# A change to a kernel

A Trainium2 kernel in Tile for eight cores. Each change is traced through the code before it is run; then its result is given, and at the end why.

## The inputs

From the reference program:

~~~python
D_MODEL = 2048
BATCH = 1
SEQ = 512
DEPTH = 1
CHUNK = 64
W_A = D_MODEL // 2
W_B = D_MODEL // 2
D_MIX = W_A + W_B
H_A = 8
D_K = W_A // H_A
D_V = W_A // H_A
CONV_WIDTH = 31
N_IN = 4 * W_A + 3 * W_B
EPS = 1e-6
LB_FLOOR = 1e-30
kernel_name = "hgrn2_conformer_hybrid_trunk"
_drawn_inputs = setup_float32
def setup_float32(seed: int = 0) -> dict:
    key = jax.random.key(0)
    ks = jax.random.split(key, 12)
    f32 = jnp.float32
    x = jax.random.normal(ks[0], (BATCH, SEQ, D_MODEL), f32)
    pre_norm_g = 1.0 + 0.05 * jax.random.normal(ks[1], (DEPTH, D_MODEL), f32)
    post_norm_g = 1.0 + 0.05 * jax.random.normal(ks[2], (DEPTH, D_MODEL), f32)
    w_in = jax.random.normal(ks[3], (DEPTH, D_MODEL, N_IN), f32) * D_MODEL ** -0.5
    lb_logits = 0.5 * jax.random.normal(ks[4], (DEPTH, W_A), f32)
    hg_norm_g = 1.0 + 0.05 * jax.random.normal(ks[5], (DEPTH, D_V), f32)
    dw_kernel = jax.random.normal(ks[6], (DEPTH, CONV_WIDTH, W_B), f32) * CONV_WIDTH ** -0.5
    dw_bias = 0.02 * jax.random.normal(ks[7], (DEPTH, W_B), f32)
    conv_ln_g = 1.0 + 0.05 * jax.random.normal(ks[8], (DEPTH, W_B), f32)
    conv_ln_b = 0.02 * jax.random.normal(ks[9], (DEPTH, W_B), f32)
    w_out = jax.random.normal(ks[10], (DEPTH, D_MIX, D_MODEL), f32) * D_MIX ** -0.5
    return {"x": x, "pre_norm_g": pre_norm_g, "post_norm_g": post_norm_g, "w_in": w_in,
            "lb_logits": lb_logits, "hg_norm_g": hg_norm_g, "dw_kernel": dw_kernel,
            "dw_bias": dw_bias, "conv_ln_g": conv_ln_g, "conv_ln_b": conv_ln_b, "w_out": w_out}
def setup_float32(seed=0):
    import zlib
    import numpy as np
    out = dict(_drawn_inputs(seed))
    spreads = {}
    factors = {'dw_bias': 3.836, 'conv_ln_g': 2.777, 'conv_ln_b': 7.651}
    for name, (base, spread) in spreads.items():
        noise = np.random.default_rng([zlib.crc32(name.encode()), seed]).standard_normal(out[name].shape)
        drawn = base * np.exp(spread * noise) if base else spread * noise
        out[name] = __import__('jax').numpy.asarray(drawn.astype(out[name].dtype))
    for name, factor in factors.items():
        out[name] = (out[name] * factor).astype(out[name].dtype)
    return out
def setup_inputs():
    return {k: jnp.asarray(v).astype(jnp.bfloat16) for k, v in setup_float32(0).items()}
~~~

## The kernel

This version passes the check below.

~~~python
import numpy as np
import ml_dtypes
import concourse.bass as bass
import concourse.tile as tile
from concourse import mybir
F32 = mybir.dt.float32
BF = mybir.dt.bfloat16
U16 = mybir.dt.uint16
ALU = mybir.AluOpType
ACT = mybir.ActivationFunctionType
AX = mybir.AxisListType
P = 128
T = 512
D = 2048
KT = D // P
NTT = T // P
DS = D // 8
TAPS = 31
EPS = 1e-6
LB_FLOOR = 1e-30
LEVELS = [1, 2, 4, 8, 16, 32, 64]
GROUPS = [list(range(8))]
G_Q, G_F, G_V, G_GA, G_U, G_UG, G_GB = range(7)
R_LB, R_HG, R_DB, R_LG, R_LBI, R_DW, R_ALL = 16, 17, 18, 19, 20, 21, 52
def input_shard_spec():
    ax = ("core_a", "core_b", "hbm")
    return {
        "lb_logits": (None, ax),
        "dw_kernel": (None, None, ax),
        "dw_bias": (None, ax),
        "conv_ln_g": (None, ax),
        "conv_ln_b": (None, ax),
        "post_norm_g": (None, ax),
        "w_out": (None, None, ax),
    }
C_MASK, C_ONE2, C_ALL = 0, 448, 456
def _const_tables():
    s = np.arange(P)[:, None]
    ident = np.eye(P, dtype=np.float32)
    masks = []
    for m in LEVELS:
        nb = P // (2 * m)
        t = np.concatenate([np.arange(j * 2 * m + m, j * 2 * m + 2 * m) for j in range(nb)])[None, :]
        masks.append(((s // (2 * m)) == (t // (2 * m))) & ((s % (2 * m)) < m))
    masks = np.concatenate(masks, axis=1).astype(np.float32)
    one2 = np.zeros((P, 8), np.float32)
    one2[:, 0] = 1.0
    one2[:, 3] = 1.0
    one2[:, 4] = 1.0 / P
    cb = np.concatenate([masks, one2], axis=1).astype(ml_dtypes.bfloat16)
    sel = np.zeros((16, 2), np.float32)
    sel[0::2, 0] = 1.0 / 1024
    sel[1::2, 1] = 1.0 / 1024
    return ident.astype(ml_dtypes.bfloat16), cb, sel
def kernel(tc: tile.TileContext, ins: dict, outs: list) -> None:
    nc = tc.nc
    out = outs[0]
    x = ins["x"][0]
    w_in = ins["w_in"][0]
    w_out = ins["w_out"][0]
    pid = nc.partition_id()
    id_np, cb_np, sel_np = _const_tables()
    id_d = nc.inline_tensor(id_np, name="idtab")
    cb_d = nc.inline_tensor(cb_np, name="cbtab")
    sel_d = nc.inline_tensor(sel_np, name="seltab")
    from contextlib import ExitStack
    with ExitStack() as es:
        const = es.enter_context(tc.sbuf_pool(name="const", bufs=1))
        big = es.enter_context(tc.sbuf_pool(name="big", bufs=1))
        wk = es.enter_context(tc.sbuf_pool(name="wk", bufs=2))
        pp = es.enter_context(tc.psum_pool(name="pp", bufs=1))
        pt = es.enter_context(tc.psum_pool(name="pt", bufs=3))
        py = es.enter_context(tc.psum_pool(name="py", bufs=4))
        nc.scalar.preload_act_table_set("sigmoid_and_others")
        xt = [big.tile([P, D], BF, name=f"x{i}") for i in range(NTT)]
        wg = {g: big.tile([P, KT, P], BF, name=f"w{g}") for g in range(7)}
        wo = big.tile([P, KT, DS], BF, name="wo")
        def load_x(i):
            nc.sync.dma_start(out=xt[i][:], in_=x[i * P:(i + 1) * P, :])
        def load_w(g):
            nc.sync.dma_start(
                out=wg[g][:],
                in_=w_in[:, bass.ds(pid * P + g * 1024, P)].rearrange("(k p) n -> p k n", p=P))
        ident_t = const.tile([P, P], BF, name="ident")
        ident = ident_t[:]
        vec = const.tile([R_ALL, P], BF, name="vec")
        cb = const.tile([P, C_ALL], BF, name="cb")
        sel = const.tile([16, 2], F32, name="sel")
        gpost = const.tile([P, DS], BF, name="gpost")
        nc.scalar.dma_start(out=ident, in_=id_d[:, :])
        nc.gpsimd.dma_start(out=vec[0:16, :], in_=ins["pre_norm_g"].rearrange("a (k p) -> (a k) p", p=P))
        load_x(0)
        nc.scalar.dma_start(out=vec[R_LB:R_LB + 1, :], in_=ins["lb_logits"][:, :])
        nc.scalar.dma_start(out=vec[R_DW:R_DW + TAPS, :], in_=ins["dw_kernel"][0])
        nc.gpsimd.dma_start(out=vec[R_HG:R_HG + 1, :], in_=ins["hg_norm_g"][:, :])
        nc.gpsimd.dma_start(out=vec[R_DB:R_DB + 1, :], in_=ins["dw_bias"][:, :])
        nc.gpsimd.dma_start(out=vec[R_LG:R_LG + 1, :], in_=ins["conv_ln_g"][:, :])
        nc.gpsimd.dma_start(out=vec[R_LBI:R_LBI + 1, :], in_=ins["conv_ln_b"][:, :])
        load_x(1)
        load_w(G_F)
        load_x(2)
        load_x(3)
        for g in (G_Q, G_UG, G_U, G_V, G_GA, G_GB):
            load_w(g)
            if g == G_Q:
                nc.sync.dma_start(out=cb[:], in_=cb_d[:, :])
        nc.sync.dma_start(out=wo[:], in_=w_out.rearrange("(k p) n -> p k n", p=P))
        nc.sync.dma_start(out=sel[:], in_=sel_d[:, :])
        nc.sync.dma_start(out=gpost[:], in_=ins["post_norm_g"][:, :].to_broadcast([P, DS]))
        negh = const.tile([P, 4], F32, name="negh")
        nc.gpsimd.memset(negh[:], -0.5)
        euler = const.tile([P, 1], F32, name="euler")
        nc.gpsimd.memset(euler[:], float(np.e))
        ones = const.tile([P, P], BF, name="ones")
        nc.gpsimd.memset(ones[:], 1.0)
        apad = big.tile([P, T + TAPS - 1], BF, name="apad")
        nc.gpsimd.memset(apad[:, 0:TAPS - 1], 0.0)
        kbs = []
        for li in range(7):
            kb = big.tile([P, T], BF, name=f"kb{li}")
            nc.gpsimd.memset(kb[:], 0.0)
            kbs.append(kb)
        shall = big.tile([16, T], F32, name="shall")
        mxa = [big.tile([P, 8, 256], BF, name=f"mxa{h}") for h in range(2)]
        mxb = [big.tile([P, 8, 256], BF, name=f"mxb{h}") for h in range(2)]
        fin = [big.tile([P, 8, DS // 2 + 1], F32, name=f"fin{i}") for i in range(NTT)]
        cc = es.enter_context(tc.collective(
            replica_groups=GROUPS, shared_outs=[t[:] for t in [shall] + mxa + mxb + fin], sems=9))
        sem_i = [0]
        def gather(dst, src, pattern):
            s_ = cc.sems[sem_i[0]]
            sem_i[0] += 1
            inc = cc.remote_dma_broadcast_einops(dst[:], src, remote_sem=s_, repeat=pattern)
            cc.wait_inc(s_, inc, acquire=[dst[:]])
        vps = pt.tile([P, R_ALL], BF, name="vps", tag="pt")
        nc.tensor.transpose(vps[:], vec[:], ident_t[0:R_ALL, 0:R_ALL])
        vt = const.tile([P, R_ALL], F32, name="vt")
        nc.vector.tensor_copy(vt[:], vps[:])
        lbt = const.tile([P, 6], F32, name="lbt")
        lg = vt[:, R_LB:R_LB + 1]
        oml = lbt[:, 4:5]
        lbf = lbt[:, 5:6]
        def lower_bound():
            nc.vector.tensor_tensor(out=lbt[:, 0:1], in0=lg, in1=lg, op=ALU.max)
            nc.vector.tensor_tensor(out=lbt[:, 0:1], in0=lg, in1=lbt[:, 0:1], op=ALU.subtract)
            nc.gpsimd.tensor_tensor(out=lbt[:, 1:2], in0=euler[:], in1=lbt[:, 0:1], op=ALU.pow)
            nc.vector.reciprocal(lbt[:, 2:3], lbt[:, 1:2])
            nc.vector.tensor_tensor(out=lbt[:, 1:2], in0=lbt[:, 1:2], in1=lbt[:, 2:3], op=ALU.mult)
            nc.vector.tensor_tensor(out=lbt[:, 3:4], in0=lbt[:, 1:2], in1=lbt[:, 1:2], op=ALU.subtract)
            nc.vector.tensor_scalar(oml, lbt[:, 3:4], -1.0, 1.0, ALU.mult, ALU.add)
            nc.vector.tensor_scalar(lbf, lbt[:, 3:4], LB_FLOOR, None, ALU.max)
        hT = big.tile([P, KT, T], BF, name="hT")
        def transposed(i):
            st = wk.tile([P, 4], F32, name="st", bufs=4)
            ja = wk.tile([P, 1024], BF, name="ja")
            jb = wk.tile([P, 1024], BF, name="jb")
            nc.scalar.activation(ja[:], xt[i][:, 0:1024], ACT.Square, accum_out=st[:, 0:1])
            nc.vector.scalar_tensor_tensor(
                jb[:], xt[i][:, 1024:2048], 1.0, xt[i][:, 1024:2048], ALU.mult, ALU.mult,
                accum_out=st[:, 1:2])
            nc.vector.tensor_tensor(out=st[:, 2:3], in0=st[:, 0:1], in1=st[:, 1:2], op=ALU.add)
            nc.vector.tensor_scalar(st[:, 2:3], st[:, 2:3], 1.0 / D, EPS, ALU.mult, ALU.add)
            nc.gpsimd.tensor_tensor(out=st[:, 3:4], in0=st[:, 2:3], in1=negh[:, 0:1], op=ALU.pow)
            dg = wk.tile([P, P], BF, name="dg")
            nc.vector.tensor_scalar(dg[:], ident, st[:, 3:4], None, ALU.mult)
            for kk in range(0, KT, 4):
                ps = pt.tile([P, 4, P], F32, name="tp", tag="pt")
                for k in range(4):
                    nc.tensor.matmul(ps[:, k, :], lhsT=xt[i][:, (kk + k) * P:(kk + k + 1) * P], rhs=dg[:],
                                     start=True, stop=True)
                if (kk // 4) % 2 == 0:
                    nc.vector.tensor_tensor(
                        out=hT[:, kk:kk + 4, i * P:(i + 1) * P], in0=ps[:],
                        in1=vt[:, kk:kk + 4].unsqueeze(2).to_broadcast([P, 4, P]), op=ALU.mult)
                else:
                    for k in range(4):
                        nc.scalar.mul(hT[:, kk + k, i * P:(i + 1) * P], ps[:, k, :], vt[:, kk + k:kk + k + 1])
        def project(g):
            ps = (py.tile([P, T], F32, name="pj", tag="py") if g == G_UG
                  else pp.tile([P, T], F32, name="pj", tag="pp"))
            for k in range(KT):
                nc.tensor.matmul(ps[:], lhsT=wg[g][:, k, :], rhs=hT[:, k, :], start=(k == 0), stop=(k == KT - 1))
            return ps
        fps = py.tile([P, T], F32, name="fps", tag="py")
        def project_f(i):
            sl = slice(i * P, (i + 1) * P)
            for k in range(KT):
                nc.tensor.matmul(fps[:, sl], lhsT=wg[G_F][:, k, :], rhs=hT[:, k, sl],
                                 start=(k == 0), stop=(k == KT - 1))
        transposed(0)
        transposed(1)
        lower_bound()
        project_f(0)
        project_f(1)
        transposed(2)
        project_f(2)
        transposed(3)
        project_f(3)
        diag = big.tile([P, TAPS, P], BF, name="diag")
        def taps(lo, hi):
            for k in range(lo, min(hi, TAPS)):
                nc.gpsimd.tensor_scalar(diag[:, k, :], ident, vt[:, R_DW + k:R_DW + k + 1], None, ALU.mult)
        ps = fps
        sf = wk.tile([P, T], F32, name="sf", bufs=1)
        snf = wk.tile([P, T], F32, name="snf", bufs=1)
        nc.scalar.activation(snf[:], ps[:], ACT.Sigmoid, scale=-1.0)
        nc.scalar.activation(sf[:], ps[:], ACT.Sigmoid)
        Km = wk.tile([P, T], F32, name="Km", bufs=1)
        nc.vector.tensor_scalar(Km[:], snf[:], oml, None, ALU.mult)
        f = wk.tile([P, T], F32, name="f", bufs=1)
        nc.vector.tensor_scalar(f[:], sf[:], oml, lbf, ALU.mult, ALU.add)
        k0 = wk.tile([P, T], BF, name="k0", bufs=1)
        nc.gpsimd.tensor_copy(k0[:], Km[:])
        tots = [f]
        for li, m in enumerate(LEVELS):
            nb = T // (2 * m)
            tv = tots[-1][:].rearrange("p (b two) -> p b two", two=2)
            kv = Km[:].rearrange("p (b two m) -> p b two m", two=2, m=m)
            kbv = kbs[li][:].rearrange("p (b two m) -> p b two m", two=2, m=m)
            nc.gpsimd.tensor_copy(kbv[:, :, 0, :], kv[:, :, 0, :])
            nc.vector.tensor_tensor(out=kv[:, :, 0, :], in0=kv[:, :, 0, :],
                                    in1=tv[:, :, 1:2].to_broadcast([P, nb, m]), op=ALU.mult)
            ntot = wk.tile([P, nb], F32, name=f"tot{li}", bufs=1)
            nc.vector.tensor_tensor(out=ntot[:], in0=tv[:, :, 0], in1=tv[:, :, 1], op=ALU.mult)
            tots.append(ntot)
            taps(li * 5, li * 5 + 5)
        tot = tots[-1]
        kf = wk.tile([P, T], BF, name="kf", bufs=1)
        nc.gpsimd.tensor_copy(kf[:], Km[:])
        ps = project(G_Q)
        qs = wk.tile([P, T], F32, name="qs", bufs=1)
        nc.scalar.mul(qs[:], ps[:], float(P) ** -0.5)
        q0 = wk.tile([P, T], BF, name="q0", bufs=1)
        nc.scalar.copy(q0[:], qs[:])
        Qm = wk.tile([P, T], F32, name="Qm", bufs=1)
        nc.vector.tensor_tensor(out=Qm[:], in0=qs[:], in1=f[:], op=ALU.mult)
        qbs = []
        for li, m in enumerate(LEVELS):
            nb = T // (2 * m)
            qv = Qm[:].rearrange("p (b two m) -> p b two m", two=2, m=m)
            tv = tots[li][:].rearrange("p (b two) -> p b two", two=2)
            qb = wk.tile([P, T // 2], BF, name=f"qb{li}", bufs=1)
            nc.scalar.copy(qb[:].rearrange("p (b m) -> p b m", m=m), qv[:, :, 1, :])
            nc.vector.tensor_tensor(out=qv[:, :, 1, :], in0=qv[:, :, 1, :],
                                    in1=tv[:, :, 0:1].to_broadcast([P, nb, m]), op=ALU.mult)
            qbs.append(qb)
        qf = wk.tile([P, T], BF, name="qf", bufs=1)
        nc.scalar.copy(qf[:], Qm[:])
        ps = project(G_UG)
        sug = wk.tile([P, T], F32, name="sug", bufs=1)
        nc.scalar.activation(sug[:], ps[:], ACT.Sigmoid)
        ps = project(G_U)
        nc.vector.tensor_tensor(out=apad[:, TAPS - 1:], in0=ps[:], in1=sug[:], op=ALU.mult)
        S = big.tile([P, T], BF, name="S")
        dps = pt.tile([P, NTT, P], F32, name="dps", tag="pt")
        for c in range(NTT):
            nc.tensor.matmul(dps[:, c, :], lhsT=k0[:, c * P:(c + 1) * P], rhs=q0[:, c * P:(c + 1) * P],
                             start=True, stop=True)
        nc.vector.tensor_tensor(out=S[:].rearrange("p (c t) -> p c t", c=NTT), in0=dps[:],
                                in1=ident.unsqueeze(1).to_broadcast([P, NTT, P]), op=ALU.mult)
        for li, m in enumerate(LEVELS):
            lps = pt.tile([P, NTT, 64], F32, name="lps", tag="pt")
            for c in range(NTT):
                nc.tensor.matmul(lps[:, c, :], lhsT=kbs[li][:, c * P:(c + 1) * P],
                                 rhs=qbs[li][:, c * 64:(c + 1) * 64], start=True, stop=True)
            sv = S[:].rearrange("p (c b two m) -> p c b two m", c=NTT, two=2, m=m)
            mk = cb[:, C_MASK + li * 64:C_MASK + (li + 1) * 64].bitcast(U16)
            mk = mk.rearrange("p (b m) -> p b m", m=m)
            for c in range(NTT):
                nc.vector.copy_predicated(sv[:, c, :, 1, :], mk,
                                          lps[:, c, :].rearrange("p (b m) -> p b m", m=m))
        vps4 = py.tile([P, NTT, P], F32, name="vps4", tag="py")
        for i in range(NTT):
            for k in range(KT):
                nc.tensor.matmul(vps4[:, i, :], lhsT=hT[:, k, i * P:(i + 1) * P], rhs=wg[G_V][:, k, :],
                                 start=(k == 0), stop=(k == KT - 1))
        vsb = big.tile([P, NTT, P], BF, name="vsb")
        nc.scalar.copy(vsb[:], vps4[:])
        kn_ps = pt.tile([P, 3, P], BF, name="kn_ps", tag="pt")
        for c in range(3):
            nc.tensor.transpose(kn_ps[:, c, :], kf[:, c * P:(c + 1) * P], ident)
        kn = wk.tile([P, 3, P], BF, name="kn", bufs=1)
        nc.scalar.copy(kn[:], kn_ps[:])
        ups = pt.tile([P, 3, P], F32, name="ups", tag="pt")
        for c in range(3):
            nc.tensor.matmul(ups[:, c, :], lhsT=kn[:, c, :], rhs=vsb[:, c, :], start=True, stop=True)
        st1 = wk.tile([P, 3, P], F32, name="st1", bufs=1)
        stb = wk.tile([P, 3, P], BF, name="stb", bufs=1)
        nc.vector.tensor_copy(st1[:, 0, :], ups[:, 0, :])
        nc.vector.scalar_tensor_tensor(st1[:, 1, :], st1[:, 0, :], tot[:, 1:2], ups[:, 1, :], ALU.mult, ALU.add)
        nc.vector.scalar_tensor_tensor(st1[:, 2, :], st1[:, 1, :], tot[:, 2:3], ups[:, 2, :], ALU.mult, ALU.add)
        nc.gpsimd.tensor_copy(stb[:], st1[:])
        ops = py.tile([P, T], F32, name="ops", tag="py")
        for c in range(NTT):
            sl = slice(c * P, (c + 1) * P)
            nc.tensor.matmul(ops[:, sl], lhsT=vsb[:, c, :], rhs=S[:, sl], start=True, stop=(c == 0))
            if c:
                nc.tensor.matmul(ops[:, sl], lhsT=stb[:, c - 1, :], rhs=qf[:, sl], start=False, stop=True)
        ps = project(G_GA)
        sga = wk.tile([P, T], F32, name="sga", bufs=1)
        nc.scalar.activation(sga[:], ps[:], ACT.Sigmoid)
        nc.vector.scalar_tensor_tensor(sga[:], ps[:], vt[:, R_HG:R_HG + 1], sga[:], ALU.mult, ALU.mult)
        osq = wk.tile([P, T], BF, name="osq", bufs=1)
        nc.scalar.activation(osq[:], ops[:], ACT.Square)
        onum = wk.tile([P, T], F32, name="onum", bufs=1)
        nc.vector.tensor_tensor(out=onum[:], in0=ops[:], in1=sga[:], op=ALU.mult)
        oms = pt.tile([P, NTT], F32, name="oms", tag="pt")
        for i in range(NTT):
            nc.tensor.matmul(oms[:, i:i + 1], lhsT=osq[:, i * P:(i + 1) * P], rhs=cb[:, C_ONE2 + 4:C_ONE2 + 5],
                             start=True, stop=True)
        orr = wk.tile([P, 2 * NTT], F32, name="orr", bufs=1)
        nc.vector.tensor_scalar(orr[:, 0:4], oms[:], EPS, None, ALU.add)
        nc.gpsimd.tensor_tensor(out=orr[:, 4:8], in0=orr[:, 0:4], in1=negh[:], op=ALU.pow)
        odg = wk.tile([P, NTT, P], BF, name="odg", bufs=1)
        rbc = pt.tile([P, T], F32, name="rbc", tag="pt")
        for i in range(NTT):
            nc.vector.tensor_scalar(odg[:, i, :], ident, orr[:, 4 + i:5 + i], None, ALU.mult)
            nc.tensor.matmul(rbc[:, i * P:(i + 1) * P], lhsT=ones[:], rhs=odg[:, i, :], start=True, stop=True)
        mixa = [big.tile([P, 256], BF, name=f"mixa{h}") for h in range(2)]
        for h in range(2):
            nc.vector.tensor_tensor(out=mixa[h][:], in0=onum[:, h * 256:(h + 1) * 256],
                                    in1=rbc[:, h * 256:(h + 1) * 256], op=ALU.mult)
        cps = py.tile([P, T], F32, name="cps", tag="py")
        for k in range(TAPS):
            nc.tensor.matmul(cps[:], lhsT=diag[:, k, :], rhs=apad[:, k:k + T], start=(k == 0), stop=(k == TAPS - 1))
        yb = big.tile([P, T], BF, name="yb")
        ysq = wk.tile([P, T], BF, name="ysq", bufs=1)
        nc.scalar.activation(yb[:], cps[:], ACT.Identity, bias=vt[:, R_DB:R_DB + 1])
        nc.scalar.activation(ysq[:], cps[:], ACT.Square, bias=vt[:, R_DB:R_DB + 1])
        sps = pt.tile([2, T], F32, name="sps", tag="pt")
        nc.tensor.matmul(sps[:], lhsT=cb[:, C_ONE2:C_ONE2 + 2], rhs=yb[:], start=True, stop=False)
        nc.tensor.matmul(sps[:], lhsT=cb[:, C_ONE2 + 2:C_ONE2 + 4], rhs=ysq[:], start=False, stop=True)
        shl = big.tile([2, T], F32, name="shl")
        nc.vector.tensor_copy(shl[:], sps[:])
        for h in range(2):
            gather(mxa[h], mixa[h][:], "R p f -> S p R f")
        gather(shall, shl[:], "R p f -> S (R p) f")
        ps = project(G_GB)
        sgb = wk.tile([P, T], F32, name="sgb", bufs=1)
        nc.scalar.activation(sgb[:], ps[:], ACT.Sigmoid)
        nc.vector.tensor_tensor(out=sgb[:], in0=ps[:], in1=sgb[:], op=ALU.mult)
        yps = [py.tile([P, DS], F32, name=f"yps{i}", tag="py") for i in range(NTT)]
        def y_half(i, src, o):
            for k in range(8):
                nc.tensor.matmul(yps[i][:], lhsT=src[i // 2][:, k, (i % 2) * P:(i % 2 + 1) * P],
                                 rhs=wo[:, o + k, :], start=(o + k == 0), stop=(o + k == 15))
        for i in range(NTT):
            y_half(i, mxa, 0)
        lst = pt.tile([P, NTT, 2], F32, name="lst", tag="pt")
        for i in range(NTT):
            nc.tensor.matmul(lst[:, i, :], lhsT=shall[:, i * P:(i + 1) * P], rhs=sel[:], start=True, stop=True)
        lv = wk.tile([P, 6, NTT], F32, name="lv", bufs=1)
        nc.vector.tensor_copy(lv[:, 0:2, :].rearrange("p a b -> p b a"), lst[:])
        nc.vector.tensor_tensor(out=lv[:, 2, :], in0=lv[:, 0, :], in1=lv[:, 0, :], op=ALU.mult)
        nc.vector.tensor_tensor(out=lv[:, 2, :], in0=lv[:, 1, :], in1=lv[:, 2, :], op=ALU.subtract)
        nc.vector.tensor_scalar(lv[:, 2, :], lv[:, 2, :], 0.0, EPS, ALU.max, ALU.add)
        nc.gpsimd.tensor_tensor(out=lv[:, 3, :], in0=lv[:, 2, :], in1=negh[:], op=ALU.pow)
        nc.vector.tensor_tensor(out=lv[:, 4, :], in0=lv[:, 0, :], in1=lv[:, 3, :], op=ALU.mult)
        ldg = wk.tile([P, 2, NTT, P], BF, name="ldg", bufs=1)
        lr = pt.tile([P, T], F32, name="lr", tag="pt")
        lm = pt.tile([P, T], F32, name="lm", tag="pt")
        for i in range(NTT):
            nc.vector.tensor_scalar(ldg[:, 0, i, :], ident, lv[:, 3, i:i + 1], None, ALU.mult)
            nc.tensor.matmul(lr[:, i * P:(i + 1) * P], lhsT=ones[:], rhs=ldg[:, 0, i, :], start=True, stop=True)
            nc.vector.tensor_scalar(ldg[:, 1, i, :], ident, lv[:, 4, i:i + 1], None, ALU.mult)
            nc.tensor.matmul(lm[:, i * P:(i + 1) * P], lhsT=ones[:], rhs=ldg[:, 1, i, :], start=True, stop=True)
        yn = wk.tile([P, T], F32, name="yn", bufs=1)
        sy = wk.tile([P, T], F32, name="sy", bufs=1)
        mixb = [big.tile([P, 256], BF, name=f"mixb{h}") for h in range(2)]
        for h in range(2):
            sl = slice(h * 256, (h + 1) * 256)
            nc.vector.tensor_tensor(out=yn[:, sl], in0=yb[:, sl], in1=lr[:, sl], op=ALU.mult)
            nc.vector.tensor_tensor(out=yn[:, sl], in0=yn[:, sl], in1=lm[:, sl], op=ALU.subtract)
            nc.scalar.activation(sy[:, sl], yn[:, sl], ACT.Sigmoid, scale=vt[:, R_LG:R_LG + 1],
                                 bias=vt[:, R_LBI:R_LBI + 1])
            nc.vector.tensor_scalar(yn[:, sl], yn[:, sl], vt[:, R_LG:R_LG + 1], vt[:, R_LBI:R_LBI + 1],
                                    ALU.mult, ALU.add)
            nc.vector.tensor_tensor(out=yn[:, sl], in0=yn[:, sl], in1=sgb[:, sl], op=ALU.mult)
            nc.vector.tensor_tensor(out=mixb[h][:], in0=yn[:, sl], in1=sy[:, sl], op=ALU.mult)
            gather(mxb[h], mixb[h][:], "R p f -> S p R f")
        for i in range(NTT):
            y_half(i, mxb, 8)
            yv = yps[i][:]
            ys = big.tile([P, DS // 2 + 1], F32, name=f"ys{i}")
            jq = wk.tile([P, DS], BF, name="jq")
            nc.scalar.activation(jq[:], yv, ACT.Square, accum_out=ys[:, DS // 2:])
            nc.vector.tensor_tensor(out=ys[:, 0:DS // 2].bitcast(BF), in0=yv, in1=gpost[:], op=ALU.mult)
            gather(fin[i], ys[:], "R p f -> S p R f")
            ss = wk.tile([P, 4], F32, name="ss", bufs=4)
            nc.vector.tensor_reduce(ss[:, 0:1], fin[i][:, :, DS // 2],
                                    axis=AX.X, op=ALU.add)
            nc.vector.tensor_scalar(ss[:, 1:2], ss[:, 0:1], 1.0 / D, EPS, ALU.mult, ALU.add)
            nc.gpsimd.tensor_tensor(out=ss[:, 2:3], in0=ss[:, 1:2], in1=negh[:, 0:1], op=ALU.pow)
            fo = big.tile([P, 8, DS], BF, name=f"fo{i}")
            xv = xt[i][:].rearrange("p (r n) -> p r n", r=8)
            nc.scalar.mul(fo[:, 4:8, :], fin[i][:, 4:8, 0:DS // 2].bitcast(BF), ss[:, 2:3])
            nc.vector.scalar_tensor_tensor(fo[:, 0:4, :], fin[i][:, 0:4, 0:DS // 2].bitcast(BF), ss[:, 2:3], xv[:, 0:4, :],
                                           ALU.mult, ALU.add)
            nc.gpsimd.tensor_tensor(out=fo[:, 4:6, :], in0=fo[:, 4:6, :], in1=xv[:, 4:6, :], op=ALU.add)
            nc.vector.tensor_tensor(out=fo[:, 6:8, :], in0=fo[:, 6:8, :], in1=xv[:, 6:8, :], op=ALU.add)
            nc.sync.dma_start(out=out[0, i * P:(i + 1) * P, :], in_=fo[:].rearrange("p r n -> p (r n)"))
~~~

## The check

Each version is built for the chip and then run in the instruction-level simulator with its race detector on. The run must end, and the outputs must be finite and agree with the reference within bounds. A version can fail by a data race, a semaphore race, a deadlock, NaN or inf, wrong values, a read of memory that it has not written, or a refusal by the build. The simulator fills memory that was never written with NaN and refuses most reads of bytes that still belong to an earlier tile. Tile gives a tile its slot at its first write; tiles of one tag take their slots in the order in which the code first writes them, while other ready work may be reordered; a deadlock over slots is found when the kernel is built. The race detector takes semaphore waits and drains, with what follows from them, as order. Queue order serves between TensorE's matmuls and transposes, except in the row-tile case below; on another engine it does not order a compute instruction's write after an earlier compute instruction's read, whatever the distance. It also counts as data races, when nothing orders them, two engines on one PSUM bank and 32-partition quadrant, reads included; two matmuls from different row tiles of one tiling mode into one bank and quadrant; and two Pool instructions in which different Q7 cores both read or both write the same 16 partitions, the cores being counted from each operand's start partition. A wait on an engine's compute instruction covers its earlier compute instructions. Most reads of SBUF or PSUM bytes last written under another tensor's name are refused, padding included.

## Change 1, to the kernel above

~~~diff
--- before.py
+++ after.py
@@ -21,7 +21,9 @@
 LEVELS = [1, 2, 4, 8, 16, 32, 64]
 GROUPS = [list(range(8))]
 G_Q, G_F, G_V, G_GA, G_U, G_UG, G_GB = range(7)
-R_LB, R_HG, R_DB, R_LG, R_LBI, R_DW, R_ALL = 16, 17, 18, 19, 20, 21, 52
+R_LB, R_HG, R_DB, R_LG, R_LBI, R_DW, R_ALL = 0, 1, 2, 3, 4, 5, 36
+NTB = 8
+AW = T + 4 * (NTB - 1)
 def input_shard_spec():
     ax = ("core_a", "core_b", "hbm")
     return {
@@ -33,7 +35,7 @@
         "post_norm_g": (None, ax),
         "w_out": (None, None, ax),
     }
-C_MASK, C_ONE2, C_ALL = 0, 448, 456
+C_MASK, C_ONE2, C_I4, C_ALL = 0, 448, 456, 488
 def _const_tables():
     s = np.arange(P)[:, None]
     ident = np.eye(P, dtype=np.float32)
@@ -47,7 +49,8 @@
     one2[:, 0] = 1.0
     one2[:, 3] = 1.0
     one2[:, 4] = 1.0 / P
-    cb = np.concatenate([masks, one2], axis=1).astype(ml_dtypes.bfloat16)
+    i4 = np.tile(np.eye(32, dtype=np.float32), (4, 1))
+    cb = np.concatenate([masks, one2, i4], axis=1).astype(ml_dtypes.bfloat16)
     sel = np.zeros((16, 2), np.float32)
     sel[0::2, 0] = 1.0 / 1024
     sel[1::2, 1] = 1.0 / 1024
@@ -83,20 +86,21 @@
                 in_=w_in[:, bass.ds(pid * P + g * 1024, P)].rearrange("(k p) n -> p k n", p=P))
         ident_t = const.tile([P, P], BF, name="ident")
         ident = ident_t[:]
+        gvec = const.tile([16, P], BF, name="gvec")
         vec = const.tile([R_ALL, P], BF, name="vec")
         cb = const.tile([P, C_ALL], BF, name="cb")
         sel = const.tile([16, 2], F32, name="sel")
         gpost = const.tile([P, DS], BF, name="gpost")
+        load_x(0)
+        nc.scalar.dma_start(out=gvec[:], in_=ins["pre_norm_g"].rearrange("a (k p) -> (a k) p", p=P))
         nc.scalar.dma_start(out=ident, in_=id_d[:, :])
-        nc.gpsimd.dma_start(out=vec[0:16, :], in_=ins["pre_norm_g"].rearrange("a (k p) -> (a k) p", p=P))
-        load_x(0)
-        nc.scalar.dma_start(out=vec[R_LB:R_LB + 1, :], in_=ins["lb_logits"][:, :])
+        nc.gpsimd.dma_start(out=vec[R_LB:R_LB + 1, :], in_=ins["lb_logits"][:, :])
         nc.scalar.dma_start(out=vec[R_DW:R_DW + TAPS, :], in_=ins["dw_kernel"][0])
+        load_x(1)
         nc.gpsimd.dma_start(out=vec[R_HG:R_HG + 1, :], in_=ins["hg_norm_g"][:, :])
         nc.gpsimd.dma_start(out=vec[R_DB:R_DB + 1, :], in_=ins["dw_bias"][:, :])
         nc.gpsimd.dma_start(out=vec[R_LG:R_LG + 1, :], in_=ins["conv_ln_g"][:, :])
         nc.gpsimd.dma_start(out=vec[R_LBI:R_LBI + 1, :], in_=ins["conv_ln_b"][:, :])
-        load_x(1)
         load_w(G_F)
         load_x(2)
         load_x(3)
@@ -107,19 +111,17 @@
         nc.sync.dma_start(out=wo[:], in_=w_out.rearrange("(k p) n -> p k n", p=P))
         nc.sync.dma_start(out=sel[:], in_=sel_d[:, :])
         nc.sync.dma_start(out=gpost[:], in_=ins["post_norm_g"][:, :].to_broadcast([P, DS]))
+        ones = const.tile([P, P], BF, name="ones")
+        nc.vector.memset(ones[:], 1.0)
+        warm = big.tile([P, T], BF, name="warm")
+        nc.vector.memset(warm[:], 1.0)
         negh = const.tile([P, 4], F32, name="negh")
         nc.gpsimd.memset(negh[:], -0.5)
         euler = const.tile([P, 1], F32, name="euler")
         nc.gpsimd.memset(euler[:], float(np.e))
-        ones = const.tile([P, P], BF, name="ones")
-        nc.gpsimd.memset(ones[:], 1.0)
-        apad = big.tile([P, T + TAPS - 1], BF, name="apad")
-        nc.gpsimd.memset(apad[:, 0:TAPS - 1], 0.0)
-        kbs = []
-        for li in range(7):
-            kb = big.tile([P, T], BF, name=f"kb{li}")
-            nc.gpsimd.memset(kb[:], 0.0)
-            kbs.append(kb)
+        wps = pp.tile([P, T], F32, name="wps", tag="pp")
+        for r in range(11):
+            nc.tensor.matmul(wps[:], lhsT=ones[:], rhs=warm[:], start=True, stop=True)
         shall = big.tile([16, T], F32, name="shall")
         mxa = [big.tile([P, 8, 256], BF, name=f"mxa{h}") for h in range(2)]
         mxb = [big.tile([P, 8, 256], BF, name=f"mxb{h}") for h in range(2)]
@@ -132,15 +134,21 @@
             sem_i[0] += 1
             inc = cc.remote_dma_broadcast_einops(dst[:], src, remote_sem=s_, repeat=pattern)
             cc.wait_inc(s_, inc, acquire=[dst[:]])
-        vps = pt.tile([P, R_ALL], BF, name="vps", tag="pt")
-        nc.tensor.transpose(vps[:], vec[:], ident_t[0:R_ALL, 0:R_ALL])
+        gps = pt.tile([P, 16], BF, name="gps", tag="pt")
+        nc.tensor.transpose(gps[:], gvec[:], ident_t[0:16, 0:16])
+        gt = const.tile([P, 16], F32, name="gt")
+        nc.vector.tensor_copy(gt[:], gps[:])
         vt = const.tile([P, R_ALL], F32, name="vt")
-        nc.vector.tensor_copy(vt[:], vps[:])
+        vtb = const.tile([P, TAPS], BF, name="vtb")
         lbt = const.tile([P, 6], F32, name="lbt")
         lg = vt[:, R_LB:R_LB + 1]
         oml = lbt[:, 4:5]
         lbf = lbt[:, 5:6]
         def lower_bound():
+            vps = pt.tile([P, R_ALL], BF, name="vps", tag="pt")
+            nc.tensor.transpose(vps[:], vec[:], ident_t[0:R_ALL, 0:R_ALL])
+            nc.vector.tensor_copy(vt[:], vps[:])
+            nc.vector.tensor_copy(vtb[:], vps[:, R_DW:R_ALL])
             nc.vector.tensor_tensor(out=lbt[:, 0:1], in0=lg, in1=lg, op=ALU.max)
             nc.vector.tensor_tensor(out=lbt[:, 0:1], in0=lg, in1=lbt[:, 0:1], op=ALU.subtract)
             nc.gpsimd.tensor_tensor(out=lbt[:, 1:2], in0=euler[:], in1=lbt[:, 0:1], op=ALU.pow)
@@ -171,10 +179,10 @@
                 if (kk // 4) % 2 == 0:
                     nc.vector.tensor_tensor(
                         out=hT[:, kk:kk + 4, i * P:(i + 1) * P], in0=ps[:],
-                        in1=vt[:, kk:kk + 4].unsqueeze(2).to_broadcast([P, 4, P]), op=ALU.mult)
+                        in1=gt[:, kk:kk + 4].unsqueeze(2).to_broadcast([P, 4, P]), op=ALU.mult)
                 else:
                     for k in range(4):
-                        nc.scalar.mul(hT[:, kk + k, i * P:(i + 1) * P], ps[:, k, :], vt[:, kk + k:kk + k + 1])
+                        nc.scalar.mul(hT[:, kk + k, i * P:(i + 1) * P], ps[:, k, :], gt[:, kk + k:kk + k + 1])
         def project(g):
             ps = (py.tile([P, T], F32, name="pj", tag="py") if g == G_UG
                   else pp.tile([P, T], F32, name="pj", tag="pp"))
@@ -196,10 +204,30 @@
         project_f(2)
         transposed(3)
         project_f(3)
-        diag = big.tile([P, TAPS, P], BF, name="diag")
-        def taps(lo, hi):
-            for k in range(lo, min(hi, TAPS)):
-                nc.gpsimd.tensor_scalar(diag[:, k, :], ident, vt[:, R_DW + k:R_DW + k + 1], None, ALU.mult)
+        kbs = []
+        for li in range(7):
+            kb = big.tile([P, T], BF, name=f"kb{li}")
+            nc.gpsimd.memset(kb[:], 0.0)
+            kbs.append(kb)
+        apad = big.tile([P, AW + 4], BF, name="apad")
+        nc.gpsimd.memset(apad[:, 0:TAPS - 1], 0.0)
+        nc.gpsimd.memset(apad[:, T + TAPS - 1:], 0.0)
+        wsh = const.tile([P, 4, NTB], BF, name="wsh")
+        nc.gpsimd.memset(wsh[:], 0.0)
+        tps = pt.tile([P, 4, TAPS], F32, name="tps", tag="pt")
+        erep = const.tile([P, 4, 4, 32], BF, name="erep")
+        nc.vector.tensor_copy(erep[:], ident.rearrange("p (g c) -> p g c", g=4).unsqueeze(2).to_broadcast([P, 4, 4, 32]))
+        for g in range(4):
+            nc.tensor.matmul(tps[:, g, :], lhsT=erep[:, g, :, :].rearrange("p j c -> p (j c)"),
+                             rhs=vtb[:], start=True, stop=True)
+        for j in range(4):
+            nb = len(range(j, TAPS, 4))
+            nc.vector.tensor_copy(wsh[32 * j:32 * j + 32, :, 0:nb], tps[32 * j:32 * j + 32, :, j::4])
+        wd = big.tile([P, 4, NTB, 32], BF, name="wd")
+        for g in range(4):
+            nc.gpsimd.tensor_tensor(
+                out=wd[:, g, :, :], in0=cb[:, C_I4:C_I4 + 32].unsqueeze(1).to_broadcast([P, NTB, 32]),
+                in1=wsh[:, g, :].unsqueeze(2).to_broadcast([P, NTB, 32]), op=ALU.mult)
         ps = fps
         sf = wk.tile([P, T], F32, name="sf", bufs=1)
         snf = wk.tile([P, T], F32, name="snf", bufs=1)
@@ -223,7 +251,6 @@
             ntot = wk.tile([P, nb], F32, name=f"tot{li}", bufs=1)
             nc.vector.tensor_tensor(out=ntot[:], in0=tv[:, :, 0], in1=tv[:, :, 1], op=ALU.mult)
             tots.append(ntot)
-            taps(li * 5, li * 5 + 5)
         tot = tots[-1]
         kf = wk.tile([P, T], BF, name="kf", bufs=1)
         nc.gpsimd.tensor_copy(kf[:], Km[:])
@@ -250,7 +277,14 @@
         sug = wk.tile([P, T], F32, name="sug", bufs=1)
         nc.scalar.activation(sug[:], ps[:], ACT.Sigmoid)
         ps = project(G_U)
-        nc.vector.tensor_tensor(out=apad[:, TAPS - 1:], in0=ps[:], in1=sug[:], op=ALU.mult)
+        nc.vector.tensor_tensor(out=apad[:, TAPS - 1:T + TAPS - 1], in0=ps[:], in1=sug[:], op=ALU.mult)
+        vps4 = py.tile([P, NTT, P], F32, name="vps4", tag="py")
+        for i in range(NTT):
+            for k in range(KT):
+                nc.tensor.matmul(vps4[:, i, :], lhsT=hT[:, k, i * P:(i + 1) * P], rhs=wg[G_V][:, k, :],
+                                 start=(k == 0), stop=(k == KT - 1))
+        vsb = big.tile([P, NTT, P], BF, name="vsb")
+        nc.scalar.copy(vsb[:], vps4[:])
         S = big.tile([P, T], BF, name="S")
         dps = pt.tile([P, NTT, P], F32, name="dps", tag="pt")
         for c in range(NTT):
@@ -269,13 +303,6 @@
             for c in range(NTT):
                 nc.vector.copy_predicated(sv[:, c, :, 1, :], mk,
                                           lps[:, c, :].rearrange("p (b m) -> p b m", m=m))
-        vps4 = py.tile([P, NTT, P], F32, name="vps4", tag="py")
-        for i in range(NTT):
-            for k in range(KT):
-                nc.tensor.matmul(vps4[:, i, :], lhsT=hT[:, k, i * P:(i + 1) * P], rhs=wg[G_V][:, k, :],
-                                 start=(k == 0), stop=(k == KT - 1))
-        vsb = big.tile([P, NTT, P], BF, name="vsb")
-        nc.scalar.copy(vsb[:], vps4[:])
         kn_ps = pt.tile([P, 3, P], BF, name="kn_ps", tag="pt")
         for c in range(3):
             nc.tensor.transpose(kn_ps[:, c, :], kf[:, c * P:(c + 1) * P], ident)
@@ -296,6 +323,31 @@
             nc.tensor.matmul(ops[:, sl], lhsT=vsb[:, c, :], rhs=S[:, sl], start=True, stop=(c == 0))
             if c:
                 nc.tensor.matmul(ops[:, sl], lhsT=stb[:, c - 1, :], rhs=qf[:, sl], start=False, stop=True)
+        acv = big.tile([P, 4, AW], BF, name="acv")
+        for j in range(4):
+            for g in range(4):
+                o_, i_ = acv[32 * j:32 * j + 32, g, :], apad[32 * g:32 * g + 32, j:j + AW]
+                if g == 3:
+                    nc.scalar.copy(o_, i_)
+                elif g == 2:
+                    nc.gpsimd.tensor_copy(o_, i_)
+                else:
+                    nc.vector.tensor_copy(o_, i_)
+        cps = py.tile([P, T], F32, name="cps", tag="py")
+        for b in range(NTB):
+            for g in range(4):
+                nc.tensor.matmul(cps[32 * g:32 * g + 32, :], lhsT=wd[:, g, b, :], rhs=acv[:, g, 4 * b:4 * b + T],
+                                 start=(b == 0), stop=(b == NTB - 1))
+        yb = big.tile([P, T], BF, name="yb")
+        ysq = wk.tile([P, T], BF, name="ysq", bufs=1)
+        nc.scalar.activation(yb[:], cps[:], ACT.Identity, bias=vt[:, R_DB:R_DB + 1])
+        nc.scalar.activation(ysq[:], cps[:], ACT.Square, bias=vt[:, R_DB:R_DB + 1])
+        sps = pt.tile([2, T], F32, name="sps", tag="pt")
+        nc.tensor.matmul(sps[:], lhsT=cb[:, C_ONE2:C_ONE2 + 2], rhs=yb[:], start=True, stop=False)
+        nc.tensor.matmul(sps[:], lhsT=cb[:, C_ONE2 + 2:C_ONE2 + 4], rhs=ysq[:], start=False, stop=True)
+        shl = big.tile([2, T], F32, name="shl")
+        nc.vector.tensor_copy(shl[:], sps[:])
+        gather(shall, shl[:], "R p f -> S (R p) f")
         ps = project(G_GA)
         sga = wk.tile([P, T], F32, name="sga", bufs=1)
         nc.scalar.activation(sga[:], ps[:], ACT.Sigmoid)
@@ -320,21 +372,8 @@
         for h in range(2):
             nc.vector.tensor_tensor(out=mixa[h][:], in0=onum[:, h * 256:(h + 1) * 256],
                                     in1=rbc[:, h * 256:(h + 1) * 256], op=ALU.mult)
-        cps = py.tile([P, T], F32, name="cps", tag="py")
-        for k in range(TAPS):
-            nc.tensor.matmul(cps[:], lhsT=diag[:, k, :], rhs=apad[:, k:k + T], start=(k == 0), stop=(k == TAPS - 1))
-        yb = big.tile([P, T], BF, name="yb")
-        ysq = wk.tile([P, T], BF, name="ysq", bufs=1)
-        nc.scalar.activation(yb[:], cps[:], ACT.Identity, bias=vt[:, R_DB:R_DB + 1])
-        nc.scalar.activation(ysq[:], cps[:], ACT.Square, bias=vt[:, R_DB:R_DB + 1])
-        sps = pt.tile([2, T], F32, name="sps", tag="pt")
-        nc.tensor.matmul(sps[:], lhsT=cb[:, C_ONE2:C_ONE2 + 2], rhs=yb[:], start=True, stop=False)
-        nc.tensor.matmul(sps[:], lhsT=cb[:, C_ONE2 + 2:C_ONE2 + 4], rhs=ysq[:], start=False, stop=True)
-        shl = big.tile([2, T], F32, name="shl")
-        nc.vector.tensor_copy(shl[:], sps[:])
         for h in range(2):
             gather(mxa[h], mixa[h][:], "R p f -> S p R f")
-        gather(shall, shl[:], "R p f -> S (R p) f")
         ps = project(G_GB)
         sgb = wk.tile([P, T], F32, name="sgb", bufs=1)
         nc.scalar.activation(sgb[:], ps[:], ACT.Sigmoid)
@@ -344,8 +383,6 @@
             for k in range(8):
                 nc.tensor.matmul(yps[i][:], lhsT=src[i // 2][:, k, (i % 2) * P:(i % 2 + 1) * P],
                                  rhs=wo[:, o + k, :], start=(o + k == 0), stop=(o + k == 15))
-        for i in range(NTT):
-            y_half(i, mxa, 0)
         lst = pt.tile([P, NTT, 2], F32, name="lst", tag="pt")
         for i in range(NTT):
             nc.tensor.matmul(lst[:, i, :], lhsT=shall[:, i * P:(i + 1) * P], rhs=sel[:], start=True, stop=True)
@@ -364,6 +401,8 @@
             nc.tensor.matmul(lr[:, i * P:(i + 1) * P], lhsT=ones[:], rhs=ldg[:, 0, i, :], start=True, stop=True)
             nc.vector.tensor_scalar(ldg[:, 1, i, :], ident, lv[:, 4, i:i + 1], None, ALU.mult)
             nc.tensor.matmul(lm[:, i * P:(i + 1) * P], lhsT=ones[:], rhs=ldg[:, 1, i, :], start=True, stop=True)
+        for i in range(NTT):
+            y_half(i, mxa, 0)
         yn = wk.tile([P, T], F32, name="yn", bufs=1)
         sy = wk.tile([P, T], F32, name="sy", bufs=1)
         mixb = [big.tile([P, 256], BF, name=f"mixb{h}") for h in range(2)]
@@ -386,6 +425,7 @@
             nc.scalar.activation(jq[:], yv, ACT.Square, accum_out=ys[:, DS // 2:])
             nc.vector.tensor_tensor(out=ys[:, 0:DS // 2].bitcast(BF), in0=yv, in1=gpost[:], op=ALU.mult)
             gather(fin[i], ys[:], "R p f -> S p R f")
+        for i in range(NTT):
             ss = wk.tile([P, 4], F32, name="ss", bufs=4)
             nc.vector.tensor_reduce(ss[:, 0:1], fin[i][:, :, DS // 2],
                                     axis=AX.X, op=ALU.add)
@@ -396,6 +436,5 @@
             nc.scalar.mul(fo[:, 4:8, :], fin[i][:, 4:8, 0:DS // 2].bitcast(BF), ss[:, 2:3])
             nc.vector.scalar_tensor_tensor(fo[:, 0:4, :], fin[i][:, 0:4, 0:DS // 2].bitcast(BF), ss[:, 2:3], xv[:, 0:4, :],
                                            ALU.mult, ALU.add)
-            nc.gpsimd.tensor_tensor(out=fo[:, 4:6, :], in0=fo[:, 4:6, :], in1=xv[:, 4:6, :], op=ALU.add)
-            nc.vector.tensor_tensor(out=fo[:, 6:8, :], in0=fo[:, 6:8, :], in1=xv[:, 6:8, :], op=ALU.add)
+            nc.vector.tensor_tensor(out=fo[:, 4:8, :], in0=fo[:, 4:8, :], in1=xv[:, 4:8, :], op=ALU.add)
             nc.sync.dma_start(out=out[0, i * P:(i + 1) * P, :], in_=fo[:].rearrange("p r n -> p (r n)"))
~~~

### Trace

1. The diff, hunk by hunk.
   - Constants: `R_*` restart at 0, `R_ALL` is 36, and `NTB = 8`, `AW = 540`. `cb` grows to 488 columns with `i4`.
   - Loads: `gvec` [16,128] takes pre_norm_g, and `vec` shrinks to 36 rows. Some issuing queues change.
   - Set-up: `ones` moves to VectorE. `warm` and eleven matmuls into `wps` (tag pp) are new.
   - `gps`/`gt` replace the first 16 columns of `vt`. `vps`, `vt` and `vtb` are written inside `lower_bound`.
   - `diag` and `taps` go. `kbs` and `apad` move later, and `wsh`, `tps` (tag pt), `erep` and `wd` arrive.
   - `vps4`/`vsb` move ahead of the `S` block.
   - `acv` arrives with 16 copies of 32 partitions each, followed by `cps` as 32 column-tiled matmuls. The `shall` gather moves ahead of the `mxa` gathers.
   - `y_half(i, mxa, 0)` moves after `lr`/`lm`. The last loop is split, and the Pool add on `fo` becomes VectorE's.

2. Rows of `vec`: are all 36 written? 0 to 4 come from five one-row loads, and `R_DW:R_DW + TAPS` is 5:36. `ident_t[0:36, 0:36]` matches `vps` [128,36]. `vt` is first read through `lg` in `lower_bound`, after its copy. `transposed(0)` and `transposed(1)` run earlier but read `gt`, which the copy of `gps` fills. Closed.

3. Convolution weights. `erep[p,g,j,c] = ident[p, 32g+c]`, so partition 32j+c of `tps[:, g, k]` is w[32g+c, k]. The lengths of `j::4` in 31 are 8, 8, 8 and 7, matching `nb`. Thus `wsh[32j+c, g, b]` is w[32g+c, 4b+j], and the missing j=3, b=7 entry stays at the memset zero. `wd` multiplies by `i4`, giving a diagonal in each 32-row block. The taps come from bf16, so no precision is lost.

4. Convolution data. `apad` has 544 columns: 0:30 zero, 30:542 from `apad[:, TAPS - 1:T + TAPS - 1]`, 542:544 zero. The copy j=0 reads 0:540 and j=3 reads 3:543, all written. `acv[:, g, 4*b:4*b+512]` ends at 540 for b=7, inside `AW`. The sum is w[32g+c, 4b+j] times apad[32g+c, t+4b+j], which is the old sum. Values agree.

5. PSUM of `cps`: four column tiles, each with 128 contraction rows, write quadrants 0 to 3 of one bank. The PSUM page of the Trainium skill says a first_mm clears only the bank × quadrants written. So `start=(b == 0)` for g=1 leaves g=0's group intact. All four span the same 128 rows, so no different row tiles meet in the bank. Closed by `cps[32 * g:32 * g + 32, :]`.

6. PSUM slots: pp 1, pt 3, py 4. In py the order is fps, pj(UG), vps4, ops, cps, yps0 to yps3. `cps` takes the slot of `fps`, whose readers are the two sigmoids. yps0 to yps3 take those of pj, vps4, ops and cps, whose readers all precede them. In pp, `wps` has no reader and precedes `project(G_Q)`. In pt, `lst`, `lr` and `lm` fit in three, and `lst` ends at the `lv` copy. No cycle appears.

7. Semaphores: gathers number 1 (`shall`) + 2 + 2 + 4 = 9, against `sems=9`, each with its own index. Every core issues them in the same order. The later use of `mxa` in `y_half` still follows its `wait_inc`. Closed.

8. Space: `diag` took 31·128·2 = 7936 bytes. `acv` takes 4320, `wd` 2048 and `erep` 1024, and `warm` adds 1024. Growth is small, so it likely fits.

9. Engine legality. The VectorE and ScalarE copies each have one input, so differing input quadrants within one instruction do not arise. GpSimd copies SBUF to SBUF, and `wd` and `wsh` are in SBUF. `fo[:, 4:8, :]` and `xv` both start at partition 0.

10. Pool neighbours of the new copies. The new line is `nc.gpsimd.tensor_copy(o_, i_)` for g=2, with `i_ = apad[64:96, j:j+540]` and `o_ = acv[32j:32j+32, 2, :]`. Every other Pool compute instruction here starts at partition 0 over 128 partitions. With cores counted from the operand's start, core 0 reads partitions 64–79 and core 1 reads 80–95. In a full-width Pool instruction those partitions belong to cores 4 and 5. The check counts different cores both reading, or both writing, the same 16 partitions as a race unless something orders the two instructions. Does something order each neighbour?

11. Among the four copies themselves: all read 64–95 with cores 0 and 1, and their writes are 0–31, 32–63, 64–95 and 96–127. No conflict there.

12. Earlier neighbours. The copies wait for VectorE's write of `apad`. In code order VectorE has by then waited for each Pool copy into `kbs`, since `kv[:, :, 0, :]` is overwritten after that read. A wait on the li=6 copy covers the memsets, `wd` and `k0`. `kf` follows that copy on Pool, and nothing on the route to the `apad` write waits for it.

13. `stb` is the next neighbour: `nc.gpsimd.tensor_copy(stb[:], st1[:])`. In code order the copies j=0 to 3 follow it directly. `stb` reads `st1` with core 4 on 64–79, and copy j=0 reads `apad` there with core 0. `stb` writes 32–47 with core 2, and copy j=1 writes those with core 0. The copy depends on `apad`, not on `stb`, and Pool has no wait on `stb`'s completion between them. The consumer of `stb` is the `ops` matmul on TensorE, and the copies do not wait for `ops`. The GPSIMD page warns that consecutive Pool instructions are not a barrier between cores.

14. Could another schedule close it? If the copies go ahead of `stb`, then `stb` waits for VectorE's `st1`, which waits for `ups`. TensorE waits on the copies only for `cps`, which the code places after `ups`. So `stb` stays unordered with them, and `kf` also stands open unless a wait on TensorE's transposes came first. The bytes belong to different tensors, so Tile's tile-access tracking has no dependence to draw. Whether the detector needs the same bytes is not fully settled, but its counting of two reads points to partitions alone.

15. Later neighbour: the `orr` pow waits through VectorE on `oms`, which follows `cps` on TensorE, and `cps` waited for the copies. That side is ordered.

16. Forecast: arithmetic, slots, bounds and gathers hold. The fault expected first is a data race between the Pool copies of `apad[64:96]` and the full-width Pool copy `stb` (or `kf`), present on either ordering traced. The remaining doubt is whether the detector pairs accesses to different tensors.

Verdict before the run: it fails with a data race (chance of passing: 24 in 100).

### Result

The version passed the check.

## Why change 1 passed

A near version was refused by the build:

~~~text
AssertionError: matmul: the stationary operand (lhsT) lowers to [[128, 128], [0, 4], [1, 32]], which must be a [K, M] pattern with exactly one free dimension (got 3 dims including the partition dim); slice or rearrange lhsT so its free dims merge (the compiler back end: "RHS AP can only have one free dimension")
~~~

From that version to this one:

~~~diff
--- before.py
+++ after.py
@@ -216,6 +216,8 @@
         nc.gpsimd.memset(wsh[:], 0.0)
         tps = pt.tile([P, 4, TAPS], F32, name="tps", tag="pt")
+        erep = const.tile([P, 4, 4, 32], BF, name="erep")
+        nc.vector.tensor_copy(erep[:], ident.rearrange("p (g c) -> p g c", g=4).unsqueeze(2).to_broadcast([P, 4, 4, 32]))
         for g in range(4):
-            nc.tensor.matmul(tps[:, g, :], lhsT=ident[:, 32 * g:32 * g + 32].unsqueeze(1).to_broadcast([P, 4, 32]),
+            nc.tensor.matmul(tps[:, g, :], lhsT=erep[:, g, :, :].rearrange("p j c -> p (j c)"),
                              rhs=vtb[:], start=True, stop=True)
         for j in range(4):
~~~

The near version shows where this change could break: the stationary operand that builds the tap table. There `lhsT=ident[:, 32 * g:32 * g + 32].unsqueeze(1).to_broadcast([P, 4, 32])` lowered to `[[128, 128], [0, 4], [1, 32]]`. The step of 0 cannot merge with the run of 32, so two free dims remain. The rule comes from the message: `lhsT` must have exactly one free dimension.

This version materialises the repetition first. `nc.vector.tensor_copy(erep[:], ...)` carries the broadcast on a VectorE input. The matmul then takes `erep[:, g, :, :].rearrange("p j c -> p (j c)")`. In the tile [P, 4, 4, 32], c steps 1 and j steps 32, so 4 × 32 merges into one run of 128. Column 32j+c of `lhsT`, which is partition 32j+c of `tps`, still selects channel 32g+c, so `tps` holds the intended weights.

`wd[:, g, b, :]`, a run of 32, also has one free dim.

The run reported no race between `nc.gpsimd.tensor_copy(o_, i_)` and `nc.gpsimd.tensor_copy(stb[:], st1[:])`. They touch different tensors. The check's words name partitions, not bytes; whether a wait made by Tile ordered them, or the detector asks for shared bytes as well, is not printed. The pass settles nothing about that pair on the chip.

The trace in hindsight. Step 13 went wrong. From "The copy depends on `apad`, not on `stb`" it concluded that nothing waits between the Pool copies. The generated waits and the scheduled order are not printed, so the absence of a wait was assumed, as was step 14's "no dependence to draw". The printed code shows only that `apad`/`acv` and `st1`/`stb` share no bytes; step 14 noted that doubt, and step 16 still forecast the race as expected first.

Step 12 is right that no printed dependence puts `kf` before the new copies. Its cover of `wd` by a wait on the li=6 copy rests on code order alone, and ready work may be reordered, so `wd` against the new copies is left as open as `kf` and `stb`.

Step 15 holds, though it gave only the code's order as its reason. `sps` is first written before `oms` in tag `pt`, and its matmul waits for `yb`, which waits for `cps`, so `oms` does follow `cps`.

Step 9 checked engines and memories but never the shape of the new `lhsT`. Step 3 used the values of `erep` without asking whether `rearrange("p j c -> p (j c)")` leaves one free dim. The strides 32 and 1 of the printed tile answer that.

To carry over. When a matmul's stationary operand becomes a repeated or rearranged view, lower it by hand and check that its free dims merge into one. Do not take a wait that the printed code does not show as a wait that is absent, since Tile generates the waits; two Q7 cores on the same 16 partitions remain a hazard to check.
